# Two-layer modulated trunk: convolution and pooling mixers with gated feed-forward blocks

A Trainium2 kernel in Tile, and a series of changes to it. Each change is traced through the code, then its result is given.

The kernel runs 1024 tokens as two chunks, A and B, of 512 through a convolution layer and a pooling layer, each followed by a feed-forward block. Most weights other than those of the modulation arrive in "raw" tiles, are split into a high and a low F32R part in "w" tiles, and each product with them is three matmuls into PSUM banks of tag "mm" (six) or "ca" (two). `run_units` emits a list of units in order, and tasks for norms, taps and modulation are stepped between the products by a model clock. Modulation columns land in `mod` and `gains`, and x is updated in place with gated results. Data dependencies, slot order within each tag and a few manual edges order the engines.

## The inputs

The reference program's inputs, by name, type and shape:

~~~text
x: float32 [1, 1024, 1024]
c: float32 [1, 1024]
ada_w: float32 [2, 1024, 6144]
ada_b: float32 [2, 6144]
norm_mix_g: float32 [2, 1024]
norm_ffn_g: float32 [2, 1024]
conv_w1: float32 [1, 1024, 2048]
conv_b1: float32 [1, 2048]
conv_wdw: float32 [1, 31, 1024]
conv_bdw: float32 [1, 1024]
conv_ln_g: float32 [1, 1024]
conv_ln_b: float32 [1, 1024]
conv_w2: float32 [1, 1024, 1024]
conv_b2: float32 [1, 1024]
pool_w: float32 [1, 4, 256, 256]
pool_ls: float32 [1, 1024]
ffn_w_gate: float32 [2, 1024, 2816]
ffn_w_up: float32 [2, 1024, 2816]
ffn_w_down: float32 [2, 2816, 1024]
final_g: float32 [1024]
~~~

## The kernel

This version passes the check below. Parts that the changes do not touch are left out, as marked.

~~~python
import math
from contextlib import ExitStack, contextmanager
import concourse.bass as bass
import concourse.tile as tile
from concourse import mybir
from concourse.masks import make_identity
from concourse._compat import with_exitstack
F32 = mybir.dt.float32
F32R = mybir.dt.float32r
I32 = mybir.dt.int32
AF = mybir.ActivationFunctionType
ALU = mybir.AluOpType
MUL, ADD, SUB = ALU.mult, ALU.add, ALU.subtract
P = 128
D = 1024
S = 1024
KT = D // P
F = 2816
NF = F // P
DEPTH = 2
CW = 31
HALO = CW - 1
WINDOWS = (2, 4, 8, 16)
PHALO = max(WINDOWS) - 1
EPS = 1e-6
CHUNKS = ((0, 512), (512, 512))
CENTRED = (0, 2, 3, 1, 5, 6, 4, 7)
ENDS = ((0, 256), (256, 256))
GROUP = 2
W_BUFS = 9
RAW_BUFS = 4
ADA_BUFS = 2
BANKS = 6
HOLD = 1
FIRST = 4
SHARED = (5, 6)
HOLD_LN = 0
PHASED = (7,)
PH = 4
SHIFTS = 8
PHTAPS = 29
PHLEN = 135
OUT_B = 3
LOAD = {"load": 6.0, "late": 15.0, "settle": 8.0, "slow": 18.0, "next": 4.0}
AHEAD = 4
STRETCH = 1.35
LATER = 300
WARM = (22, 10, 6)
EARLY_X = 4
PREPARED = 120
PLAIN = 4
UNTIL = (16, 16, 20)
OUT_AT = 6
DELAY = {"stats": 2.75, "spread": 1.5}
DELAY_BEHIND = {"stats": 8, "spread": 4}
_COLS = {}
# ... lines 57 to 64 left out
NVEC = _n
class Chunk:
    def __init__(self, i):
        self.i = i
        self.t0, self.n = CHUNKS[i]
        self.width = HALO + self.n
PRICES = {
# ... lines 72 to 75 left out
class Engine:
    def __init__(self, eng, key, clock, prices, order):
        self.eng, self.key, self.clock, self.prices, self.order = eng, key, clock, prices, order
        self.spent = 0.0
    def price(self, name, n, scalars=0):
        fixed, each, scalar = self.prices.get(name, self.prices[""])
        return fixed + n * each + scalars * scalar
    def __getattr__(self, name):
        def issue(out, *args, **kw):
            n = math.prod(out.shape[1:])
            scalars = sum(1 for a in (*args, *kw.values()) if n > 1 and hasattr(a, "shape") and a.shape[-1] == 1)
            cost = self.price(name, n, scalars)
            self.clock[self.key] = max(self.clock[self.key], self.clock["PE"]) + cost
            self.spent += cost
            self.last = self.order(getattr(self.eng, name)(out, *args, **kw))
# ... lines 91 to 93 left out
def trunk(ctx, tc, xT, c, vec, ada, adan, w1, w2, wgu, wdn, wpl, wph, out):
# ... lines 95 to 97 left out
    V_ = Engine(nc.vector, "V", clock, PRICES["V"], lambda i: order(i))
    G_ = Engine(nc.gpsimd, "G", clock, PRICES["G"], lambda i: order(i))
    S_ = Engine(nc.scalar, "S", clock, PRICES["S"], lambda i: order(i))
# ... lines 101 to 104 left out
    def matmul(out, lhsT, rhs, start, stop, **kw):
        n = out.shape[-1]
        clock["PE"] += n / 2400 * (1 if rhs.dtype == F32R else 4) + 0.0025
        last_mm[0] = nc.tensor.matmul(out, lhsT, rhs, start=start, stop=stop, **kw).ins.name
    def order(ins):
        if behind[0] and last_mm[0] is not None:
            tc.add_manual_dep(ins.ins, last_mm[0], edge, reason="behind the products")
        return ins
    class Dma:
        def dma_start(self, *a):
            return order(nc.sync.dma_start(*a))
    sync = Dma()
    last_load = [None]
    def load_next(dst, src):
        d = nc.sync.dma_start(dst, src)
        if last_load[0] is not None:
            tc.add_manual_dep(d.ins, last_load[0], edge, reason="loads in order")
        last_load[0] = d.ins.name
    def either(n):
        now = clock["PE"]
        v, g = (max(clock[e], now) + engines[e].price("tensor_tensor", n) for e in "VG")
        return V_ if v <= g else G_
    cst = ctx.enter_context(tc.tile_pool(name="cst", bufs=1))
    slots = ctx.enter_context(tc.tile_pool(name="slots", bufs=2 * KT))
    wts = ctx.enter_context(tc.tile_pool(name="wts", bufs=W_BUFS))
    raws = ctx.enter_context(tc.tile_pool(name="raws", bufs=RAW_BUFS))
    tmp = ctx.enter_context(tc.tile_pool(name="tmp", bufs=2))
    ps = ctx.enter_context(tc.tile_pool(name="ps", bufs=BANKS, space=bass.MemoryType.PSUM))
    uid = [0]
    def nm(s):
        uid[0] += 1
        return f"{s}_{uid[0]}"
# ... lines 137 to 169 left out
    class Task:
        def __init__(self, gen, urgent=False, at=None):
            self.gen, self.done, self.urgent, self.until, self.mark = gen, False, urgent, 0.0, None
            tasks.insert(0 if urgent else len(tasks) if at is None else at, self)
        def step(self, e):
            if e != "V" or self.done or clock["PE"] < self.until and not forced[0]:
                return False
            try:
                if self.mark is None:
                    self.mark = clock["PE"] - V_.spent
                said = next(self.gen)
                if said == "wait":
                    return False
                if said in LOAD:
                    self.until = clock["PE"] + LOAD[said]
                elif said is not None:
                    self.until = (self.mark + V_.spent if self.urgent else max(clock["V"], clock["S"])) + (DELAY if self.urgent or not lax[0] else DELAY_BEHIND)[said]
                    self.mark = None
            except StopIteration:
                self.done = True
                tasks.remove(self)
            return True
    chunks = A, B = [Chunk(0), Chunk(1)]
    TMPW = max(n for _, n in CHUNKS)
    def slot(ch, name, dt=F32R):
        return slots.tile([P, ch.n], dt, tag=f"s{ch.i}", name=nm(name))
    def wslot(ch, name, dt=F32):
        return slots.tile([P, ch.width], dt, tag=f"u{ch.i}", name=nm(name), bufs=KT)
    def bank(name):
        return ps.tile([P, 512], F32, tag="mm", name=nm(name))
    def spare_bank(name):
        return ps.tile([P, 512], F32, tag="ca", name=nm(name), bufs=2)
    alt = [0]
    def output(name, spread):
        if spread:
            alt[0] += 1
            if alt[0] % 4 == 0:
                return spare_bank(name)
        return bank(name)
    def temp(n, name="t", bufs=0):
        t = tmp.tile([P, TMPW], F32, tag=name if bufs else "t", name=nm(name), bufs=bufs or 4)
        return t[:, :n]
    def window(n, name):
        t = tmp.tile([P, PHALO + TMPW], F32, tag="win", name=nm(name), bufs=3)
        return t[:, :n]
    cact = cst.tile([P, D], F32, name="cact")
    vecs = cst.tile([P, NVEC], F32, name="vecs")
    x = [[cst.tile([P, ch.n], F32, name=f"x_{ch.i}_{k}") for k in range(KT)] for ch in chunks]
    for k in range(KT):
        load_next(x[0][k], xT[:, k, 0 : A.n])
    crow = raws.tile([P, D], F32, tag="raw", name="crow")[0:1]
    nc.scalar.dma_start(crow, c)
    ones = cst.tile([P, P], F32, name="ones")
    V_.memset(ones, 1.0 / D)
    S_.activation(tmp.tile([P, 16], F32, tag="col0", name="first_act", bufs=1)[:, 0:1], ones[:, 0:1], AF.Silu)
    ident = cst.tile([P, P], F32, name="ident")
    make_identity(nc, ident)
    recip = cst.tile([P, PHALO], F32, name="recip")
    for t in range(PHALO):
        G_.memset(recip[:, t : t + 1], 1.0 / (t + 1))
    ccols = cst.tile([P, KT, 32], F32, name="ccols")
    quarters = cst.tile([P, 4], F32, name="quarters")
# ... lines 232 to 235 left out
    def V(name, j, n=1):
        b = _COLS[name] + j
        return vecs[:, b : b + n]
    mod = cst.tile([P, DEPTH * 6 * KT], F32, name="mod")
    gains = cst.tile([P, 4, DEPTH * KT], F32, name="gains")
    scale_m, scale_f, gate_m, gate_f = (gains[:, i] for i in range(4))
    uhalo = cst.tile([P, KT, HALO], F32, name="uhalo")
    phalo = uhalo[:, :, :PHALO]
    st = {}
    def ada_dot(w, l, j, k):
        b = (l * 6 + j) * KT + k
        V_.scalar_tensor_tensor(w, w, 1.0, cact, op0=MUL, op1=MUL, accum_out=mod[:, b : b + 1])
    def ada_load(src):
        w = raws.tile([P, D], F32, tag="ada", name=nm("adaw"), bufs=ADA_BUFS)
        sync.dma_start(w, src)
        return w
    def ada_task(l, js):
        def gen():
            todo = [(j, k) for j in js for k in range(KT)]
            ws = [ada_load(ada[(l * 6 + j) * KT + k]) for j, k in todo[:ADA_BUFS]]
            for i, (j, k) in enumerate(todo):
                yield "next" if lax[0] else "slow"
                ada_dot(ws.pop(0), l, j, k)
                if i + ADA_BUFS < len(todo):
                    j2, k2 = todo[i + ADA_BUFS]
                    ws.append(ada_load(ada[(l * 6 + j2) * KT + k2]))
                if k == KT - 1:
                    ada_post(l, j, 0, KT, G_)
                    ada_done.add((l, j))
        return Task(gen(), False, 0)
    ada_done = set()
    def ada_post(l, j, k, n, eng):
        b = (l * 6 + j) * KT + k
        m = mod[:, b : b + n]
        eng.tensor_tensor(m, m, V("ada_b", b, n), op=ADD)
        ada_gains(l, j, k, n, eng)
# ... lines 272 to 285 left out
    Q = D // 4
    def ada_columns(js):
        todo = [(j, k) for j in js for k in range(KT)]
        src = lambda j, k: adan[k, :, (j - 2) * D : (j - 1) * D]
        ws = [ada_load(src(*t)) for t in todo[:ADA_BUFS]]
        rows, done = None, iter(())
        for i, (j, k) in enumerate(todo):
            if i % ADA_BUFS == 0:
                yield "load" if i else "late"
                next(done, None)
                if k == 0:
                    acc = bank("ada")
                if rows is not None:
                    done, rows = columns_done(j - 1, rows, acc[:, Q : Q + KT]), None
                    next(done)
            w = ws.pop(0)
            for g in range(4):
                matmul(acc[32 * g : 32 * g + 32, :Q], ccols[:, k, :], w[:, g * Q : g * Q + Q], start=k == 0, stop=k == KT - 1)
            clock["PE"] -= 1.3
            if i % ADA_BUFS == ADA_BUFS - 1:
                ws += [ada_load(src(*t)) for t in todo[i + 1 : i + 1 + ADA_BUFS]]
            if k == KT - 1:
                rows = tmp.tile([P, Q], F32, tag="rows", name=nm("rows"), bufs=1)
                S_.copy(rows, acc[:, :Q])
        held_back.append((j, rows))
    held_back = []
    def columns_done(j, rows, cols):
        for h in range(2):
            matmul(cols[:, 4 * h : 4 * h + 4], rows[:, h * P : h * P + P], quarters, start=True, stop=True)
        yield
        m = mod[:, j * KT : (j + 1) * KT]
        V_.tensor_tensor(m.rearrange("p (q h) -> p q h", h=2), cols[:, :KT].rearrange("p (h q) -> p q h", h=2),
                         V("ada_b", j * KT, KT).rearrange("p (q h) -> p q h", h=2), op=ADD)
        ada_gains(0, j, 0, KT, G_)
        ada_done.add((0, j))
    def shift(l, j, k):
        b = (l * 6 + j) * KT + k
        return mod[:, b : b + 1]
    def load_weight(src, n=D, load=nc.sync.dma_start, summed=False, low=None):
        raw = raws.tile([P, D], F32, tag="raw", name=nm("raw"))[:, :n]
        as_src = lambda t: t if len(src.shape) == 2 else t.rearrange("p (a b) -> p a b", a=src.shape[1])
        load(as_src(raw), src)
        hi, lo = (wts.tile([P, D], F32R, tag="w", name=nm("w"))[:, :n] for _ in range(2))
        S_.copy(hi, raw)
# ... lines 330 to 336 left out
    def products(out, wt, k, act, first, last, o=0, n=None):
        wk = slice(k * P, (k + 1) * P)
        for i, (wp, a) in enumerate(((0, 0), (0, 1), (1, 0))):
            cols = act[a][:, o : o + n] if n else act[a]
            matmul(out, wt[wp][:, wk], cols, start=first and i == 0, stop=last and i == 2)
    def rsqrt(v, y, t):
        V_.tensor_scalar(y.bitcast(I32), v.bitcast(I32), 1, None, op0=ALU.logical_shift_right)
        V_.tensor_scalar(y.bitcast(I32), y.bitcast(I32), -1, 0x5F3759DF, op0=MUL, op1=ADD)
        yield
        for _ in range(3):
            V_.tensor_tensor(t, v, y, op=MUL)
            yield
            V_.scalar_tensor_tensor(t, t, -0.5, y, op0=MUL, op1=MUL)
            yield
            V_.scalar_tensor_tensor(y, t, 1.5, y, op0=ADD, op1=MUL)
            yield
    def mean_rsqrt(acc, n, keep=False, tag="col1"):
        count = n // P
        yield "stats"
        b = bank("var")
        for i in range(count):
            matmul(b[:, i : i + 1], acc[:, i * P : (i + 1) * P], ones[:, 0:1], start=True, stop=True)
        v, t = b[:, :count], b[:, 16 : 16 + count]
        V_.tensor_scalar(v, v, EPS, None, op0=ADD)
        col = tmp.tile([P, 16], F32, tag=tag, name=nm("col"), bufs=1)[:, :count]
        yield from rsqrt(v, col, t)
        yield "spread"
        r = spare_bank("rstd") if "taps_done" in st else bank("rstd")
        for i in range(count):
            matmul(r[:, i * P : (i + 1) * P], col[:, i : i + 1].broadcast_to([P, P]), ident, start=True, stop=True)
        r = r[:, :n]
        if not keep:
            return r
        held = temp(n, "ny", 2)
        S_.copy(held, r)
        return held
    class Squares:
        def __init__(self, ch, psum=False):
            self.ch, self.acc, self.psum = ch, None, psum
        def add(self, k):
            ch = self.ch
            if self.acc is None:
                self.acc = bank("acc") if self.psum else temp(ch.n, "acc", 2)
                S_.activation(self.acc, x[ch.i][k], AF.Square)
            else:
# ... lines 382 to 399 left out
    def xsub(ch, k, o, n):
        return x[ch.i][k][:, o : o + n]
    def rms(ch, keep=False):
        acc = yield from sum_sq(x[ch.i], ch.n)
        return (yield from mean_rsqrt(acc, ch.n, keep))
    def now(gen):
        while True:
            try:
                next(gen)
            except StopIteration as e:
                return e.value
    def modulated(ch, l, ffn, h, rstd, k):
        lk = l * KT + k
        t = temp(ch.n)
        sc = (scale_f if ffn else scale_m)[:, lk : lk + 1]
        sh = shift(l, 3 if ffn else 0, k)
        V_.scalar_tensor_tensor(t, x[ch.i][k], sc, rstd, op0=MUL, op1=MUL)
        hi, lo = h[k]
        S_.activation(hi, t, AF.Identity, bias=sh)
        V_.scalar_tensor_tensor(lo, t, sh, hi.bitcast(F32), op0=ADD, op1=SUB)
    def norm(ch, l, ffn, key, keep=False, squares=None):
        h = [(slot(ch, "hhi"), slot(ch, "hlo")) for _ in range(KT)]
        st[key] = h
        if squares is not None:
            rstd = yield from mean_rsqrt(squares.acc, ch.n, keep)
        else:
            rstd = yield from rms(ch, keep)
        for k in range(KT):
            modulated(ch, l, ffn, h, rstd, k)
            yield
    units = []
    reserve = [0]
    def unit(emit, *weights):
        units.append((weights, emit))
    class Own:
        def __init__(self, src):
            self.src = src
    def own(unit_):
        return unit_[0], tuple(Own(w) for w in unit_[1])
    def run_units(cap, early):
# ... lines 440 to 444 left out
        def ahead():
            held = sum(cost(w) for w in loaded) + used[0] + reserve[0]
            while queue and (held + cost(queue[0]) <= cap or not loaded or isinstance(queue[0], Pair) and all(
                    isinstance(w, Pair) and w.made is not None for w in loaded)):
                w = queue.pop(0)
                held += cost(w)
                if isinstance(w, Own):
                    loaded.append(load_weight(w.src, low=V_))
                else:
                    loaded.append(w.load() if isinstance(w, Pair) else load_weight(w, summed=True))
                if len(loaded) > 1:
                    break
        st["ahead"] = ahead
        for ws, emit in units:
            took = [0]
            def take():
                ahead()
                w = loaded.pop(0)
                took[0] += cost(w)
                used[0] += cost(w)
                return w
# ... lines 466 to 483 left out
    def conv_in(*todo):
        def emit(take):
            got = {}
            for each in todo:
                if each is None:
                    finish(T["norm_b"])
                    continue
                if callable(each):
                    each()
                    continue
                ch, p = each
                conv_u(ch, p)
                wts = got.setdefault(p, [])
                b = [bank("a"), bank("g")]
                for i in range(2):
                    if len(wts) == i:
                        wts.append(take())
                    for k in range(KT):
                        products(b[i], wts[i], k, st["h", ch.i][k], k == 0, k == KT - 1)
                        if k % 4 == 3:
                            pace()
                conv_glu(ch, p, *b)
                if ch.i == 0 and p not in PHASED:
                    T["taps", 0, p] = Taps(A, p)
        tiles = list(dict.fromkeys(e[1] for e in todo if isinstance(e, tuple)))
        unit(emit, *[w1[p, i] for p in tiles for i in range(2)])
    class Taps:
        def __init__(self, ch, p):
            self.ch, self.p, self.done, self.urgent = ch, p, False, False
            self.next, self.acc, self.part, self.busy = 0, None, None, 0
            tasks.append(self)
# ... lines 515 to 561 left out
    class Phased:
        def __init__(self, i):
            self.i, self.p = i, PHASED[i]
        def load(self):
            self.w = []
            for g in range(PH):
# ... lines 568 to 592 left out
        def back(self):
            b = bank("pz")
            cols = b.rearrange("p (s q) -> p q s", q=PH)
            for q in range(PH):
# ... lines 597 to 607 left out
            st["taps", 0][p] = True
    def centred(vs, mean, n):
        held = temp(n, "ny", 2)
        S_.copy(held, mean)
        for k in range(KT):
            if k % 3 == 1:
                G_.tensor_tensor(vs[k], vs[k], held, op=SUB)
            else:
                V_.tensor_tensor(vs[k], vs[k], mean, op=SUB)
        yield
    def silu_in_order(vs, rstd, hv, n):
        last = [None]
        def chained():
            if last[0] is not None:
                tc.add_manual_dep(V_.last.ins, last[0], edge, reason="as the products take them")
            last[0] = V_.last.ins.name
        def scaled(k):
            V_.tensor_tensor(vs[k], vs[k], rstd, op=MUL)
            chained()
            sw = temp(n)
            S_.activation(sw, vs[k], AF.Silu, bias=V("conv_ln_b", k), scale=V("conv_ln_g", k))
            return sw
        ahead = [scaled(0), scaled(1)]
        for k in range(KT):
            sw = ahead.pop(0)
            hi, lo = hv[k]
            if k % 2 == 0:
# ... lines 635 to 646 left out
    def layer_norm_silu(ch):
        n = ch.n
        vs = [st["u", ch.i, k][:, HALO:] for k in range(KT)]
        acc = temp(n, "acc", 2)
        for k in range(1, KT):
            while not (st["taps", ch.i][k - 1] and st["taps", ch.i][k]):
                yield "wait"
            V_.tensor_tensor(acc, vs[0] if k == 1 else acc, vs[k], op=ADD)
            yield
        yield "stats"
        b = bank("mean")
        matmul(b, ones, acc, start=True, stop=True)
        if ch.i == 0:
            yield from centred(vs, b, n)
        else:
            for k in range(KT):
                V_.tensor_tensor(vs[k], vs[k], b, op=SUB)
                yield
        acc = yield from sum_sq([vs[k] for k in CENTRED], n)
        rstd = yield from mean_rsqrt(acc, n)
        S_.activation(tmp.tile([P, 16], F32, tag="col0", name=nm("col"), bufs=1)[:, 0:1], acc[:, 0:1], AF.Silu)
        hv = [(slot(ch, "vhi"), slot(ch, "vlo")) for _ in range(KT)]
        if ch.i == 0:
            yield from silu_in_order(vs, rstd, hv, n)
            st["v", ch.i] = hv
            return
        for k in range(KT):
            V_.tensor_tensor(vs[k], vs[k], rstd, op=MUL)
            sw = temp(n)
            S_.activation(sw, vs[k], AF.Silu, bias=V("conv_ln_b", k), scale=V("conv_ln_g", k))
            hi, lo = hv[k]
            S_.copy(hi, sw)
            either(n).tensor_tensor(lo, sw, hi.bitcast(F32), op=SUB)
            yield
        st["v", ch.i] = hv
    def conv_out(ch, squares, then=None):
        def done(d, b):
            t = temp(ch.n)
            S_.activation(t, b, AF.Identity, bias=V("conv_b2", d))
            xs = x[ch.i][d]
            V_.scalar_tensor_tensor(xs, t, gate_m[:, d : d + 1], xs, op0=MUL, op1=ADD)
            squares.add(d)
        def emit_of(ds):
            def emit(take):
                wts = [take() for _ in ds]
                bs = [bank("y") for _ in ds]
                for k in range(KT):
                    for wt, b in zip(wts, bs):
                        products(b, wt, k, st["v", ch.i][k], k == 0, k == KT - 1)
                    if len(ds) > 1:
                        pace()
                for d, b in zip(ds, bs):
                    done(d, b)
            return emit
        for ds in [(0, 1, 2), *((d,) for d in range(3, KT))]:
            unit(emit_of(ds), *[w2[d] for d in ds])
            if then is not None and len(ds) > 1:
                unit(then)
    def pool_h(ch, l):
        hp = st["hp", ch.i] = [wslot(ch, "hp") for _ in range(KT)]
        for k in range(KT):
            if ch.i == 0:
                G_.memset(hp[k][:, :PHALO], 0.0)
            else:
                G_.tensor_copy(hp[k][:, :PHALO], phalo[:, k, :])
        n = ch.n
        rstd = yield from st.pop(("spread", ch.i))
        for k in range(KT):
            lk = l * KT + k
            t = temp(n)
            V_.scalar_tensor_tensor(t, x[ch.i][k], scale_m[:, lk : lk + 1], rstd, op0=MUL, op1=MUL)
            S_.activation(hp[k][:, PHALO : PHALO + n], t, AF.Identity, bias=shift(l, 0, k))
            yield
# ... lines 720 to 746 left out
    def pool_out(ch, l, pair):
        def emit(take):
            wt = take()
            for gi in range(2):
# ... lines 751 to 757 left out
                pace()
        unit(emit, wpl[pair])
    def update(ch, d, b, gate, l):
        xs = x[ch.i][d]
        V_.scalar_tensor_tensor(xs, b, gate[:, l * KT + d : l * KT + d + 1], xs, op0=MUL, op1=ADD)
# ... lines 763 to 786 left out
    def ffn_p2(ch, l, fs, pick):
        def emit(take):
            wd = [take() for _ in fs]
            gs = [st.pop(("g", ch.i, f)) for f in fs]
            step_ = 1 if pick or fs[-1] != NF - 1 else 4
            for d0 in range(0, KT, step_):
                ds = range(d0, d0 + step_)
                bs = [output("dn", pick) for _ in ds]
                for i, (g, wt) in enumerate(zip(gs, wd)):
                    for d, b in zip(ds, bs):
                        products(b, wt, d, g, i == 0, i == len(gs) - 1)
                for d, b in zip(ds, bs):
                    update(ch, d, b, gate_f, l)
                pace()
        return emit, tuple(wdn[l, f] for f in fs)
    def ffn(ch, l, pick, at_end=False, start=0, pend=None):
        us = []
        ends = [NF - n for n in range(0, NF - start, GROUP)][::-1]
        for f0, f1 in zip([start] + ends, ends):
            fs = list(range(f0, f1))
            for i, f in enumerate(fs):
                us.append(ffn_p1(ch, l, f, pick, l == 0 and f == 0))
                if i == (len(fs) - 1 if fs[-1] == NF - 1 else 0) and pend is not None:
                    us.append(pend)
            last = at_end and fs[-1] == NF - 1
            pend = ending(ch, l, fs) if last else ffn_p2(ch, l, fs, pick)
        us.append(pend)
        return us
    H = 256
    QUAD = D // 2
    LEFT, RIGHT = slice(0, H), slice(H, 2 * H)
    FRONT, BACK = slice(0, QUAD), slice(QUAD, D)
# ... lines 819 to 844 left out
    class Pair:
        def __init__(self, ch, l, f, which):
            self.ch, self.l, self.f, self.which, self.made = ch, l, f, which, None
        def load(self):
            self.raws, self.srcs = [], []
            for i in range(2):
                raw = raws.tile([P, D], F32, tag="raw", name=nm("raw"))
# ... lines 852 to 856 left out
        def prepare(self):
# ... lines 858 to 861 left out
            def halves(src, hi, lo):
                S_.copy(hi, src)
                V_.tensor_tensor(lo, src, f32(hi), op=SUB)
                return hi, lo
            def fresh():
                t = wts.tile([P, D], F32R, tag="w", name=nm("w"))
                return t[:, FRONT], t[:, BACK]
            def summed(src):
                return halves(src, *(wslot(other, n, F32R)[:, :QUAD] for n in ("shi", "slo")))
# ... lines 871 to 888 left out
    def low_by_dma(raw, hi, lo, src):
        S_.copy(hi, raw)
        S_.activation(lo, raw, AF.Copy, scale=-1.0)
        order(nc.gpsimd.dma_start(lo, src, accum_op=ADD))
        clock["G"] = max(clock["G"], clock["PE"]) + 1.0
    def quad(out, w, acts, first):
        for k, act in enumerate(acts):
            cols = slice(k * P, (k + 1) * P)
            for i, (wp, a) in enumerate(((0, 0), (0, 1), (1, 0))):
                matmul(out, w[wp][:, cols], act[a], start=first and k + i == 0, stop=k == len(acts) - 1 and i == 2, skip_group_check=True)
    class Downs:
        def __init__(self, ch, l, fs, dps):
            self.ch, self.l, self.fs, self.dps = ch, l, fs, dps
            self.todo = [d for dp in dps for d in (2 * dp, 2 * dp + 1)]
            self.tiles, self.raw = {}, None
        def fetch(self):
            if self.raw is None:
                self.raw = raws.tile([P, D], F32, tag="raw", name=nm("raw")).rearrange("p (f d) -> p f d", f=2)
                src = wdn[self.l, self.fs[0] : self.fs[0] + 2].rearrange("f p d -> p f d")[:, :, self.dps[0] * 2 * P : (self.dps[1] + 1) * 2 * P]
                nc.sync.dma_start(self.raw, src)
        def load(self, dp):
# ... lines 910 to 914 left out
            wt = wts.tile([P, D], F32R, tag="w", name=nm("w")).rearrange("p (s f d) -> p s f d", s=2, f=2)
# ... lines 916 to 919 left out
        def slot(self):
            d = self.todo.pop(0)
            self.load(d // 2)
            wt = self.tiles[d // 2]
            b = output("dn", True)
            for i, f in enumerate(self.fs):
                g = st["g", self.ch.i, f]
                for j, (wp, a) in enumerate(((0, 0), (0, 1), (1, 0))):
                    matmul(b, wt[:, wp, i, (d % 2) * P : (d % 2 + 1) * P], g[a], start=i + j == 0, stop=i == 1 and j == 2)
            update(self.ch, d, b, gate_f, self.l)
            if d % 2 == 0:
                self.load(d // 2 + 1)
            pace()
    def ffn_pair(ch, l, me, following, downs, later):
        def emit(take):
# ... lines 935 to 945 left out
            def down():
                if downs is not None and downs.todo:
                    downs.slot()
# ... lines 949 to 973 left out
            if later is not None:
                later.load(later.dps[0])
            pace()
            down()
# ... lines 978 to 997 left out
    def alone(downs):
        def emit(take):
            while downs.todo:
                downs.slot()
            reserve[0] = 0
        return emit, ()
    def ffn_mixed(ch, l, until, at_end=False):
        before = []
        for f in range(0, PLAIN, 2):
            before += [ffn_p1(ch, l, f, True, False), ffn_p1(ch, l, f + 1, True, False)]
            if f:
                before.insert(-1, own(ffn_p2(ch, l, [f - 2, f - 1], True)))
        mates = [Pair(ch, l, f, which) for f in range(PLAIN, until, 2) for which in range(2)]
        mine, theirs = [None] * len(mates), []
# ... lines 1012 to 1020 left out
        paired = [(lambda take: mates[0].prepare(), ())]
        for i, me in enumerate(mates):
            if i + 1 == len(mates):
                paired.append((lambda take: reserve.__setitem__(0, 2), ()))
            paired.append(ffn_pair(ch, l, me, mates[i + 1] if i + 1 < len(mates) else None, mine[i], (mine + [last])[i + 1]))
        paired.append((lambda take: last.load(last.dps[1]), ()))
        rest = ffn(ch, l, True, at_end, until, ffn_p2(ch, l, [until - 2, until - 1], True))
        rest[1:1] = [alone(last)]
        if not at_end:
            rest[4] = own(rest[4])
        return before, paired, rest
    def ending(ch, l, fs):
        def scaled(k, o, n, rstd, eng):
            xs = xsub(ch, k, o, n)
            eng.tensor_tensor(xs, xs, rstd, op=MUL)
            (nc.scalar if k % 2 else nc.sync).dma_start(out[:, k, ch.t0 + o : ch.t0 + o + n], xs)
        def normed(o, n, acc, last):
            steps = mean_rsqrt(acc, n, not last)
            for said in steps:
                if said in ("stats", "spread"):
                    yield
                if said == "spread":
                    break
            for k in range(KT):
                S_.activation(xsub(ch, k, o, n), xsub(ch, k, o, n), AF.Copy, scale=V("final_g", k))
            r = now(steps)
            if last:
                held = temp(n, "ny", 2)
                S_.copy(held, r)
            for k in range(KT):
                if k % 3 == 2 or not last:
                    scaled(k, o, n, held if last else r, G_)
                else:
                    scaled(k, o, n, r, V_)
                if not last and k % 2:
                    yield
        def emit(take):
            wd = [take() for _ in fs]
            gs = [st.pop(("g", ch.i, f)) for f in fs]
            behind_it = iter(())
            for s, (o, n) in enumerate(ENDS):
                acc = temp(n, "acc", 2)
                banks = {}
                for d in range(KT):
                    if d % 2 == 0:
                        banks = {q: bank("dn") for q in (d, d + 1)}
                        for i, (g, wt) in enumerate(zip(gs, wd)):
                            for q, b in banks.items():
                                products(b[:, :n], wt, q, g, i == 0, i == len(gs) - 1, o, n)
                    b = banks[d]
                    xs = xsub(ch, d, o, n)
                    V_.scalar_tensor_tensor(xs, b[:, :n], gate_f[:, l * KT + d : l * KT + d + 1], xs, op0=MUL, op1=ADD)
                    sq = temp(n) if d else acc
                    S_.activation(sq, xs, AF.Square)
                    if d:
                        V_.tensor_tensor(acc, acc, sq, op=ADD)
                    if d == 3 or d >= 6:
                        next(behind_it, None)
                    pace()
                for _ in behind_it:
                    pass
                behind_it = normed(o, n, acc, s == len(ENDS) - 1)
                next(behind_it)
            for _ in behind_it:
                pass
        return emit, tuple(wdn[l, f] for f in fs)
    def final(ch):
        acc = yield from sum_sq(x[ch.i], ch.n)
        rstd = yield from mean_rsqrt(acc, ch.n, True)
        for k in range(KT):
            xs = x[ch.i][k]
            V_.scalar_tensor_tensor(xs, xs, V("final_g", k), rstd, op0=MUL, op1=MUL)
            nc.sync.dma_start(out[:, k, ch.t0 : ch.t0 + ch.n], xs)
            yield
    spread_c = [bank("c") for _ in range(2)]
    for h in range(2):
        matmul(spread_c[h], ones[0:1, :], crow[:, h * 512 : h * 512 + 512], start=True, stop=True)
    idle = spare_bank("idle")
    def warm(count):
        for _ in range(count):
            matmul(idle[:, :P], ones, ones, start=True, stop=True)
    acc = temp(A.n, "acc", 2)
    for k in range(KT):
        sq = temp(A.n) if k else acc
        if k == KT - 1:
            V_.tensor_tensor(sq, x[0][k], x[0][k], op=MUL)
        else:
            S_.activation(sq, x[0][k], AF.Square)
            squared = S_.last.ins.name
        if k:
            V_.tensor_tensor(acc, acc, sq, op=ADD)
    summed = V_.last.ins.name
    for h in range(2):
        S_.activation(cact[:, h * 512 : h * 512 + 512], spread_c[h], AF.Silu, scale=float(D))
        tc.add_manual_dep(S_.last.ins, squared, edge, reason="behind the squares")
    load_next(vecs, vec)
    S_.activation(ccols[:, :, 0], V("c", 0, KT), AF.Silu)
    scale_b = cst.tile([P, KT], F32, name="scale_b")
    G_.tensor_scalar(scale_b, V("ada_b", KT, KT), 1.0, None, op0=ADD)
    G_.tensor_tensor(scale_b, scale_b, V("norm_mix_g", 0, KT), op=MUL)
    ada_m = ada.rearrange("(l j k) p d -> l k p j d", l=DEPTH, j=6)
    w1k = w1[0:FIRST].rearrange("a b p (k m) -> k p (a b) m", k=KT)
    def ada_pair(k):
        w = [wts.tile([P, D], F32, tag="w", name=nm("adaw")) for _ in range(2)]
        for j in (1, 0):
            load_next(w[j], ada_m[0, k][:, j, :])
        return w
    def behind_that(name, reason):
        tc.add_manual_dep(V_.last.ins, name, edge, reason=reason)
        return V_.last.ins.name
    def gain_of(k):
        S_.activation(scale_m[:, k : k + 1], mod[:, KT + k : KT + k + 1], AF.Identity, bias=scale_b[:, k : k + 1], scale=V("norm_mix_g", k))
    warm(WARM[0])
    b = bank("var")
    count = A.n // P
    for i in range(count):
        matmul(b[:, i : i + 1], acc[:, i * P : (i + 1) * P], ones[:, 0:1], start=True, stop=True)
    w = ada_pair(0)
    ada_dot(w[1], 0, 1, 0)
    at = behind_that(summed, "while the tensor engine sums")
    gain_of(0)
    v, t = b[:, :count], b[:, 16 : 16 + count]
    V_.tensor_scalar(v, v, EPS, None, op0=ADD)
    at = behind_that(at, "in order")
    col = tmp.tile([P, 16], F32, tag="col1", name=nm("col"), bufs=1)[:, :count]
    now(rsqrt(v, col, t))
    rooted = V_.last.ins.name
    warm(WARM[1])
    r = bank("rstd")
    for i in range(count):
        matmul(r[:, i * P : (i + 1) * P], col[:, i : i + 1].broadcast_to([P, P]), ident, start=True, stop=True)
    warm(WARM[2])
    rstd_a = temp(A.n, "ny", 2)
    h_a = st["h", 0] = [(slot(A, "hhi"), slot(A, "hlo")) for _ in range(KT)]
    fb = [bank("first") for _ in range(BANKS)] + [spare_bank("first") for _ in range(2 * FIRST - BANKS)]
    for k in range(KT + 1):
        if 0 < k < KT:
# ... lines 1158 to 1169 left out
        if k < KT:
# ... lines 1171 to 1185 left out
            else:
                first_hi = S_.last.ins.name
                raw = raws.tile([P, D], F32, tag="raw", name=nm("raw"))
                load_next(raw.rearrange("p (a b) -> p a b", a=2 * FIRST), w1k[0])
                wt = [wts.tile([P, D], F32R, tag="w", name=nm("w")) for _ in range(2)]
                S_.copy(wt[0], raw)
                S_.copy(rstd_a, r)
                tc.add_manual_dep(S_.last.ins, first_hi, edge, reason="the first tile reads the bank")
# ... lines 1194 to 1200 left out
    for i in range(2):
        early.append(load_weight(w1[FIRST, i], load=load_next))
        for k in range(EARLY_X + i, KT, 2):
            load_next(x[1][k], xT[:, k, B.t0 : B.t0 + B.n])
# ... lines 1205 to 1208 left out
    T = {}
    def put(name, gen, urgent=False):
        def emit(take):
            T[name] = Task(gen(), urgent)
        unit(emit)
    def need(*names):
        unit(lambda take: finish(*(T[n] for n in names)))
    def taps(ch, *ps):
        def emit(take):
            for p in ps:
                T["taps", ch.i, p] = Taps(ch, p)
        unit(emit)
    def ada_need(*names):
        def emit(take):
            while not all(n in ada_done for n in names):
                forced[0] = True
                t = T["ada", names[0][0]]
                e = "V"
                if not step(t, e):
                    raise RuntimeError("nothing moves")
            forced[0] = False
        unit(emit)
    def ada_first(take):
        T["ada", 0] = Task(ada_columns((2, 3, 4, 5)), False, 0)
        T["ada", 0].free = True
    unit(ada_first)
    def norm_first():
        squares = Squares(B, True)
        for k in range(KT):
            squares.add(k)
            yield
        yield "settle"
        yield from norm(B, 0, False, ("h", 1), squares=squares)
    unit(lambda take: T.__setitem__("norm_b", Task(norm_first(), True)))
    taps(A, *range(FIRST))
    for p in range(FIRST, SHARED[0]):
        conv_in((A, p))
    ph = Phased(0)
    conv_in(*[(A, p) for p in SHARED], None, *[(B, p) for p in SHARED])
    conv_in((A, KT - 1), ph.load, (B, KT - 1), ph.forward)
    put("ln_a", lambda: layer_norm_silu(A), True)
    rest = list(range(SHARED[0]))
    for p in rest[: len(rest) - HOLD - HOLD_LN]:
        conv_in((B, p))
        if p < 2:
            unit(lambda take, piece=(ph.conv, ph.back)[p]: piece())
    unit(lambda take: finish(T["ada", 0]))
    unit(lambda take: finish(*(T["taps", 0, p] for p in range(KT) if p not in PHASED)))
    for p in rest[len(rest) - HOLD - HOLD_LN : len(rest) - HOLD]:
        conv_in((B, p))
    need("ln_a")
    sq_a = Squares(A)
    conv_out(A, sq_a, lambda take: [now(columns_done(*g, bank("adac"))) for g in held_back])
    unit(lambda take: T.__setitem__("norm_a", Task(norm(A, 0, True, ("h", 0), squares=sq_a), True)))
    for p in rest[len(rest) - HOLD :]:
        conv_in((B, p))
    need("norm_a")
    unit(lambda take: stretch.__setitem__(0, STRETCH))
    unit(lambda take: T.__setitem__(("ada", 1), ada_task(1, range(6))))
    taps(B, *range(KT))
    put("ln_b", lambda: layer_norm_silu(B))
    fa = ffn(A, 0, False)
    for i, (e, ws) in enumerate(fa):
        if i == len(fa) - OUT_B:
            need("ln_b")
            sq_b = Squares(B)
            conv_out(B, sq_b)
            unit(lambda take: T.__setitem__("norm_bf", Task(norm(B, 0, True, ("h", 1), squares=sq_b), True)))
        unit(e, *ws)
    need("norm_bf")
    unit(lambda take: stretch.__setitem__(0, 1.0))
    def pool_stats(ch):
        acc = yield from sum_sq(x[ch.i], ch.n)
        steps = st["spread", ch.i] = mean_rsqrt(acc, ch.n, True, "col2")
        for said in steps:
            if said == "spread":
                break
            yield said
    def pool(ch):
        st["mx"] = True
        yield from pool_h(ch, 1)
        for k in range(KT):
            yield from pool_mixed(ch, k)
    unit(lambda take: (lax.__setitem__(0, True), st.__setitem__("taps_done", True)))
    def add(us):
        for e, ws in us:
            unit(e, *ws)
    def pooled(us, ch, out_at):
        if ch.i == 0:
            ada_need((1, 0), (1, 1), (1, 2))
        put(("pool", ch.i), lambda: pool(ch))
        for i, (e, ws) in enumerate(us):
            if i == out_at:
# ... lines 1302 to 1304 left out
                if ch.i == 0:
                    ada_need((1, 3), (1, 4), (1, 5))
                put(("nf", ch.i), lambda: norm(ch, 1, True, ("hn", ch.i), True))
            unit(e, *ws)
        need(("nf", ch.i))
        unit(lambda take: st.__setitem__(("h", ch.i), st["hn", ch.i]))
    def paired(ch, us):
        need(("T", ch.i))
        add(us)
    before, pairs, rest = ffn_mixed(B, 0, UNTIL[0])
    put(("T", 1), lambda: combined(B))
    add(before[:2])
    put(("stats", 0), lambda: pool_stats(A))
    add(before[2:])
    need(("stats", 0))
    paired(B, pairs)
    pooled(rest[:-1], A, OUT_AT)
    before, pairs, rest_a = ffn_mixed(A, 1, UNTIL[1])
    add(before[:1] + rest[-1:])
    put(("T", 0), lambda: combined(A))
    add(before[1:2])
    put(("stats", 1), lambda: pool_stats(B))
    add(before[2:])
    need(("stats", 1))
    paired(A, pairs)
    pooled(rest_a[:-1], B, OUT_AT)
    before, pairs, rest = ffn_mixed(B, 1, UNTIL[2], True)
    add(before[:1] + rest_a[-1:])
    put(("T", 1), lambda: combined(B))
    add(before[1:])
    put("final_a", lambda: final(A))
    paired(B, pairs)
    add(rest)
    run_units(W_BUFS, early)
def kernel(x, c, ada_w, ada_b, norm_mix_g, norm_ffn_g, conv_w1, conv_b1, conv_wdw, conv_bdw, conv_ln_g,
           conv_ln_b, conv_w2, conv_b2, pool_w, pool_ls, ffn_w_gate, ffn_w_up, ffn_w_down, final_g):
    import numpy as np
    import concourse.bacc as _bacc
    from concourse.bass_utils import run_bass_kernel_spmd as _run
    A = lambda a: np.ascontiguousarray(np.asarray(a))
    rows = lambda a: np.asarray(a).reshape(-1, P)
    vec = np.concatenate([rows(v) for v in (
        ada_b, norm_mix_g, norm_ffn_g, conv_b1, conv_bdw, conv_ln_g, conv_ln_b, conv_b2, c, pool_ls, final_g, conv_wdw)])
    def tiles(w, f):
        w = np.asarray(w)
        return w.reshape(w.shape[0] // P, P, f, P).transpose(2, 1, 0, 3).reshape(f, P, -1)
# ... lines 1351 to 1376 left out
    for name, a in arrays.items():
        feed[f"in_{name}_dram"] = a
        args.append(nc.dram_tensor(f"in_{name}_dram", a.shape, mybir.dt.from_np(a.dtype), kind="ExternalInput").ap())
    args.append(nc.dram_tensor("out_0_dram", (P, KT, S), F32, kind="ExternalOutput").ap())
# ... lines 1381 to 1386 left out
~~~

## The check

Each version is built for the chip and then run in the instruction-level simulator with its race detector on. The run must end, and the outputs must be finite and agree with the reference within bounds. A version can fail by a data race (a PSUM bank conflict among them), a semaphore race, a deadlock, NaN or inf, wrong values, a read of memory that it has not written, or a refusal by the build. The simulator fills memory that was never written with NaN and refuses most reads of bytes that still belong to an earlier tile. Tile gives a tile its slot at its first write; tiles of one tag take their slots in the order in which the code first writes them, while other ready work may be reordered; a deadlock over slots is found when the kernel is built.

## Change 1, to the kernel above

~~~diff
--- before.py
+++ after.py
@@ -31,10 +31,10 @@
 RAW_BUFS = 4
 ADA_BUFS = 2
 BANKS = 6
-HOLD = 1
+HOLD = 0
 FIRST = 4
 SHARED = (5, 6)
-HOLD_LN = 0
+HOLD_LN = 1
 PHASED = (7,)
 PH = 4
 SHIFTS = 8
@@ -698,7 +698,8 @@
                 for d, b in zip(ds, bs):
                     done(d, b)
             return emit
-        for ds in [(0, 1, 2), *((d,) for d in range(3, KT))]:
+        n = 2 if ch.i else 3
+        for ds in [range(n), *((d,) for d in range(n, KT))]:
             unit(emit_of(ds), *[w2[d] for d in ds])
             if then is not None and len(ds) > 1:
                 unit(then)
@@ -1027,7 +1028,8 @@
         rest = ffn(ch, l, True, at_end, until, ffn_p2(ch, l, [until - 2, until - 1], True))
         rest[1:1] = [alone(last)]
         if not at_end:
-            rest[4] = own(rest[4])
+            for i in (4, 5, -1):
+                rest[i] = own(rest[i])
         return before, paired, rest
     def ending(ch, l, fs):
         def scaled(k, o, n, rstd, eng):
@@ -1229,7 +1231,7 @@
             forced[0] = False
         unit(emit)
     def ada_first(take):
-        T["ada", 0] = Task(ada_columns((2, 3, 4, 5)), False, 0)
+        T["ada", 0] = Task(ada_columns((2, 3, 4)), False, 0)
         T["ada", 0].free = True
     unit(ada_first)
     def norm_first():
@@ -1258,13 +1260,20 @@
         conv_in((B, p))
     need("ln_a")
     sq_a = Squares(A)
-    conv_out(A, sq_a, lambda take: [now(columns_done(*g, bank("adac"))) for g in held_back])
+    gates = ada_columns((5,))
+    def spread_held(take):
+        now(columns_done(*held_back.pop(), bank("adac")))
+    def gates_ahead(take):
+        spread_held(take)
+        next(gates)
+    conv_out(A, sq_a, gates_ahead)
+    unit(lambda take: next(gates))
     unit(lambda take: T.__setitem__("norm_a", Task(norm(A, 0, True, ("h", 0), squares=sq_a), True)))
     for p in rest[len(rest) - HOLD :]:
         conv_in((B, p))
     need("norm_a")
+    unit(lambda take: next(gates))
     unit(lambda take: stretch.__setitem__(0, STRETCH))
-    unit(lambda take: T.__setitem__(("ada", 1), ada_task(1, range(6))))
     taps(B, *range(KT))
     put("ln_b", lambda: layer_norm_silu(B))
     fa = ffn(A, 0, False)
@@ -1274,7 +1283,12 @@
             sq_b = Squares(B)
             conv_out(B, sq_b)
             unit(lambda take: T.__setitem__("norm_bf", Task(norm(B, 0, True, ("h", 1), squares=sq_b), True)))
+        if i == GROUP + 1:
+            unit(spread_held)
+            unit(lambda take: T.__setitem__(("ada", 1), ada_task(1, range(6))))
         unit(e, *ws)
+        if i < GROUP:
+            unit(lambda take: next(gates, None))
     need("norm_bf")
     unit(lambda take: stretch.__setitem__(0, 1.0))
     def pool_stats(ch):
~~~

The change moves the last held `conv_in` of chunk B ahead of `need("ln_a")`, regroups `conv_out` for B, owns more `rest` units, and steps `ada_columns((5,))` by hand, starting `ada_task` later. Two things are to be checked: whether the calls of `next(gates)` and `spread_held` complete `gate_f` before `update` first reads it, and whether the bank `acc` kept open between those calls leaves enough "mm" slots.

`gates` walks eight entries and yields before entries 0, 2, 4 and 6. The call in `gates_ahead` only loads two tiles. The calls after `conv_out`, after `need("norm_a")` and after unit 0 of `fa` each multiply two and load two. The fifth, after unit 1, multiplies the last two, copies `rows` and appends `(5, rows)`; `next(gates, None)` absorbs the end. Entry `(4, rows)` was popped earlier in `gates_ahead`, before `norm_a`. `ffn` emits columns 0, 1, 2 and then `ffn_p2` of [0, 1], so the first `update` is unit 3, and `unit(spread_held)` stands before it, with only the unit that starts `ada_task` between them. `gate_f` is complete there.

`acc` is written from the second call to the fifth and holds one of six "mm" slots. With `var` and `rstd` of `norm_a` that makes three. By data, its release waits for "ada" tiles, `ccols` and the single "rows" slot, already read by `spread_held`; none of these is itself a bank. `ada_task` starts after the fifth call, so each "ada" pair is freed by products written before the next pair's loads. The two-column first unit of `conv_out` for B asks for fewer "w" slots and banks than A's three, and an owned weight still opens with one "raw" and two "w" tiles in `load_weight`.

Verdict: it passes the check.

Result: the version passed the check.

## Change 2, on top of change 1

~~~diff
--- before.py
+++ after.py
@@ -41,7 +41,7 @@
 PHTAPS = 29
 PHLEN = 135
 OUT_B = 3
-LOAD = {"load": 6.0, "late": 15.0, "settle": 8.0, "slow": 18.0, "next": 4.0}
+LOAD = {"load": 6.0, "late": 15.0, "settle": 8.0, "mean": 6.0, "slow": 18.0, "next": 4.0}
 AHEAD = 4
 STRETCH = 1.35
 LATER = 300
@@ -182,6 +182,8 @@
                     return False
                 if said in LOAD:
                     self.until = clock["PE"] + LOAD[said]
+                    if said == "mean":
+                        self.mark = None
                 elif said is not None:
                     self.until = (self.mark + V_.spent if self.urgent else max(clock["V"], clock["S"])) + (DELAY if self.urgent or not lax[0] else DELAY_BEHIND)[said]
                     self.mark = None
@@ -350,12 +352,18 @@
             yield
             V_.scalar_tensor_tensor(y, t, 1.5, y, op0=ADD, op1=MUL)
             yield
-    def mean_rsqrt(acc, n, keep=False, tag="col1"):
+    def warm(count):
+        if count:
+            idle = spare_bank("idle")
+            for _ in range(count):
+                matmul(idle[:, :P], ones, ones, start=True, stop=True)
+    def mean_rsqrt(acc, n, keep=False, tag="col1", warmed=0):
         count = n // P
         yield "stats"
         b = bank("var")
         for i in range(count):
             matmul(b[:, i : i + 1], acc[:, i * P : (i + 1) * P], ones[:, 0:1], start=True, stop=True)
+        warm(warmed)
         v, t = b[:, :count], b[:, 16 : 16 + count]
         V_.tensor_scalar(v, v, EPS, None, op0=ADD)
         col = tmp.tile([P, 16], F32, tag=tag, name=nm("col"), bufs=1)[:, :count]
@@ -364,6 +372,7 @@
         r = spare_bank("rstd") if "taps_done" in st else bank("rstd")
         for i in range(count):
             matmul(r[:, i * P : (i + 1) * P], col[:, i : i + 1].broadcast_to([P, P]), ident, start=True, stop=True)
+        warm(warmed)
         r = r[:, :n]
         if not keep:
             return r
@@ -417,11 +426,11 @@
         hi, lo = h[k]
         S_.activation(hi, t, AF.Identity, bias=sh)
         V_.scalar_tensor_tensor(lo, t, sh, hi.bitcast(F32), op0=ADD, op1=SUB)
-    def norm(ch, l, ffn, key, keep=False, squares=None):
+    def norm(ch, l, ffn, key, keep=False, squares=None, warmed=0):
         h = [(slot(ch, "hhi"), slot(ch, "hlo")) for _ in range(KT)]
         st[key] = h
         if squares is not None:
-            rstd = yield from mean_rsqrt(squares.acc, ch.n, keep)
+            rstd = yield from mean_rsqrt(squares.acc, ch.n, keep, warmed=warmed)
         else:
             rstd = yield from rms(ch, keep)
         for k in range(KT):
@@ -698,8 +707,7 @@
                 for d, b in zip(ds, bs):
                     done(d, b)
             return emit
-        n = 2 if ch.i else 3
-        for ds in [range(n), *((d,) for d in range(n, KT))]:
+        for ds in [(0, 1, 2), *((d,) for d in range(3, KT))]:
             unit(emit_of(ds), *[w2[d] for d in ds])
             if then is not None and len(ds) > 1:
                 unit(then)
@@ -1097,10 +1105,6 @@
     spread_c = [bank("c") for _ in range(2)]
     for h in range(2):
         matmul(spread_c[h], ones[0:1, :], crow[:, h * 512 : h * 512 + 512], start=True, stop=True)
-    idle = spare_bank("idle")
-    def warm(count):
-        for _ in range(count):
-            matmul(idle[:, :P], ones, ones, start=True, stop=True)
     acc = temp(A.n, "acc", 2)
     for k in range(KT):
         sq = temp(A.n) if k else acc
@@ -1268,7 +1272,7 @@
         next(gates)
     conv_out(A, sq_a, gates_ahead)
     unit(lambda take: next(gates))
-    unit(lambda take: T.__setitem__("norm_a", Task(norm(A, 0, True, ("h", 0), squares=sq_a), True)))
+    unit(lambda take: T.__setitem__("norm_a", Task(norm(A, 0, True, ("h", 0), squares=sq_a, warmed=10), True)))
     for p in rest[len(rest) - HOLD :]:
         conv_in((B, p))
     need("norm_a")
~~~

The change gives each `warm` call with a non-zero count its own `idle` tile, lets `mean_rsqrt` issue warming products for `norm_a`, adds a "mean" entry, and restores the three-column first unit of `conv_out` for B. Two things are to be checked: whether each `idle` tile gets and frees one of the two "ca" slots in write order, and whether the warming products leave the banks `b` and `r` intact.

`warm` now has one definition, and each call with a non-zero count makes one "ca" tile that only its own loop writes and nothing reads. In the printed lines the write order is three startup `idle` tiles (22, 10 and 6 products), two `first` banks (2 * 4 - 6), then two `idle` tiles of ten products from `norm_a`. Each `idle` ends with its last product, whose operands are only `ones`, so its slot passes on in that order. `norm_a` stands behind `need("ln_a")`, which needs every column of A, so both `first` banks have been read by then. The other printed callers keep `warmed=0`, and `if count:` then makes no tile.

In `norm_a`, `b` and `r` are "mm" tiles, since "taps_done" is set in `st` later. Six "mm" and two "ca" tiles of 512 F32 are 2048 bytes each, eight separate banks. The Trainium skill's PSUM page states that a first matmul clears written-bits only in its own bank, so `var` and `rstd` stay intact.

No printed line yields "mean". `conv_out` for B takes columns (0, 1, 2) and five singles, with six of nine "w" slots and three banks.

Verdict: it passes the check.

Result: the version passed the check.

## Change 3, to the kernel above

~~~diff
--- before.py
+++ after.py
@@ -41,7 +41,7 @@
 PHTAPS = 29
 PHLEN = 135
 OUT_B = 3
-LOAD = {"load": 6.0, "late": 15.0, "settle": 8.0, "slow": 18.0, "next": 4.0}
+LOAD = {"load": 6.0, "late": 15.0, "settle": 8.0, "mean": 6.0, "slow": 18.0, "next": 4.0}
 AHEAD = 4
 STRETCH = 1.35
 LATER = 300
@@ -182,6 +182,8 @@
                     return False
                 if said in LOAD:
                     self.until = clock["PE"] + LOAD[said]
+                    if said == "mean":
+                        self.mark = None
                 elif said is not None:
                     self.until = (self.mark + V_.spent if self.urgent else max(clock["V"], clock["S"])) + (DELAY if self.urgent or not lax[0] else DELAY_BEHIND)[said]
                     self.mark = None
@@ -653,7 +655,7 @@
                 yield "wait"
             V_.tensor_tensor(acc, vs[0] if k == 1 else acc, vs[k], op=ADD)
             yield
-        yield "stats"
+        yield "stats" if ch.i else "mean"
         b = bank("mean")
         matmul(b, ones, acc, start=True, stop=True)
         if ch.i == 0:
@@ -698,7 +700,8 @@
                 for d, b in zip(ds, bs):
                     done(d, b)
             return emit
-        for ds in [(0, 1, 2), *((d,) for d in range(3, KT))]:
+        n = 2 if ch.i else 3
+        for ds in [range(n), *((d,) for d in range(n, KT))]:
             unit(emit_of(ds), *[w2[d] for d in ds])
             if then is not None and len(ds) > 1:
                 unit(then)
~~~

The change has `layer_norm_silu` yield a fixed "mean" delay for chunk A, with `Task.step` clearing `mark`, and makes the first unit of `conv_out` two columns wide for chunk B. Two things are to be checked: whether `step` handles "mean" so that `ln_a` resumes with `acc` complete, and whether the regrouped units of `conv_out` still cover every column within the `wts` and bank slots.

`layer_norm_silu` for A writes `acc` in seven adds, k = 1 to 7, and only then reaches `yield "stats" if ch.i else "mean"`. "mean" is a key of `LOAD` with 6.0, so `Task.step` takes the first branch, sets `self.until = clock["PE"] + 6.0` and clears `mark`. The next step that passes the clock test sets `mark` afresh, so the later "stats" of `mean_rsqrt` finds a number in it. The second branch, whose tables `DELAY` and `DELAY_BEHIND` lack "mean", is not entered for it. The delay moves where `matmul(b, ones, acc, start=True, stop=True)` is emitted; its read of `acc` is a tracked dependency on all seven adds.

For B the groups are `range(2)` and the singles 2 to 7, eight columns; for A `range(3)` and 3 to 7, also eight. Each unit lists `w2[d] for d in ds` and `emit` takes one weight per d, so the counts agree. Two columns hold four of nine "w" slots and two of six banks, less than A's six and three. `squares.add(d)` still runs from 0 to 7.

Verdict: it passes the check.

Result: the version passed the check.

## Change 4, on top of change 2

~~~diff
--- before.py
+++ after.py
@@ -662,7 +662,7 @@
                 yield "wait"
             V_.tensor_tensor(acc, vs[0] if k == 1 else acc, vs[k], op=ADD)
             yield
-        yield "stats"
+        yield "stats" if ch.i else "mean"
         b = bank("mean")
         matmul(b, ones, acc, start=True, stop=True)
         if ch.i == 0:
@@ -707,7 +707,8 @@
                 for d, b in zip(ds, bs):
                     done(d, b)
             return emit
-        for ds in [(0, 1, 2), *((d,) for d in range(3, KT))]:
+        n = 2 if ch.i else 3
+        for ds in [range(n), *((d,) for d in range(n, KT))]:
             unit(emit_of(ds), *[w2[d] for d in ds])
             if then is not None and len(ds) > 1:
                 unit(then)
@@ -1036,8 +1037,7 @@
         rest = ffn(ch, l, True, at_end, until, ffn_p2(ch, l, [until - 2, until - 1], True))
         rest[1:1] = [alone(last)]
         if not at_end:
-            for i in (4, 5, -1):
-                rest[i] = own(rest[i])
+            rest[4] = own(rest[4])
         return before, paired, rest
     def ending(ch, l, fs):
         def scaled(k, o, n, rstd, eng):
@@ -1105,6 +1105,10 @@
     spread_c = [bank("c") for _ in range(2)]
     for h in range(2):
         matmul(spread_c[h], ones[0:1, :], crow[:, h * 512 : h * 512 + 512], start=True, stop=True)
+    idle = spare_bank("idle")
+    def warm(count):
+        for _ in range(count):
+            matmul(idle[:, :P], ones, ones, start=True, stop=True)
     acc = temp(A.n, "acc", 2)
     for k in range(KT):
         sq = temp(A.n) if k else acc
~~~

The change adds the "mean" delay for chunk A, narrows the first unit of `conv_out` for B, owns only `rest[4]`, and again defines the startup `idle` tile and `warm` beside the earlier helper. Two things are to be checked: whether the fewer owned units fit the `raws` and `wts` slots, and whether every `idle` tile written by `warm` frees its "ca" slot before later `spare_bank` tiles need it.

`own` changes only how `run_units` loads a weight: `load_weight(w.src, low=V_)` in place of `summed=True`. Both forms open with one "raw" tile and two "w" tiles, so owning only `rest[4]` asks for no more of these. Those units also come long after `norm_a`.

The two `def warm` statements bind one local name of `trunk`, and the startup one, reached later, wins. It writes the single startup `idle`. `mean_rsqrt` calls `warm(warmed)` twice, and `norm_a` passes `warmed=10`. The writers of `idle` are thus 22 + 10 + 6 products at startup and twenty more inside `norm_a`, so its "ca" slot cannot be released before them.

Tag "ca" has two slots. `idle` holds one, the first spare bank of `fb` takes the other, and the second spare bank has none. The `(a b)` order of `w1k` suggests that the two spare banks are the two halves of column 3, which `conv_glu` takes together, so the first cannot give up its slot before the second is written. The second therefore waits for `idle`, which waits for the products in `norm_a`. `norm_a` needs the squares from `conv_out` of A, that needs `ln_a`, and `layer_norm_silu` needs the taps of all eight columns. One of the first four columns needs the bank that has no slot. The circle is closed and the build deadlocks.

Verdict: it deadlocks.

Result: the version deadlocked.

~~~text
DeadlockException: Deadlock detected!
Tile first_41_265 (needed by I-291, InstMatmult from kernel.py::108) is waiting for a slot of tag 'ca' of pool 'ps' (bufs=2); all of that tag's slots are held by first_40_264, idle_3_143.
Tile w_69_443 (needed by I-445, InstTensorTensor from kernel.py::90) is waiting for a slot of tag 'w' of pool 'wts' (bufs=9); all of that tag's slots are held by w_44_273, w_45_274, w_50_316, w_51_317, w_56_358, w_57_359, w_62_400, w_63_401, w_68_442.
Tile acc_110_659 (needed by I-660, InstActivation from kernel.py::90) is waiting for a slot of tag 'mm' of pool 'ps' (bufs=6); all of that tag's slots are held by first_34_258, first_35_259, first_36_260, first_37_261, first_38_262, first_39_263.
If the tiles on a line above must be live at the same time, raise bufs= for their tag or give some of them another tag.
[cut]
~~~

## Change 5, to the kernel above

~~~diff
--- before.py
+++ after.py
@@ -1229,7 +1229,7 @@
             forced[0] = False
         unit(emit)
     def ada_first(take):
-        T["ada", 0] = Task(ada_columns((2, 3, 4, 5)), False, 0)
+        T["ada", 0] = Task(ada_columns((2, 3, 4)), False, 0)
         T["ada", 0].free = True
     unit(ada_first)
     def norm_first():
~~~

The change drops index 5 from the list of modulation groups that `ada_first` hands to `ada_columns`, leaving 2, 3 and 4. Two things are to be checked: whether the rows left in `held_back` are spread before `norm_a` reads the gains they feed, and whether every layer-0 column of `mod` and `gains` that `modulated` and `update` read is written first.

`ada_columns((2, 3, 4))` walks 24 entries. Groups 2 and 3 are spread inside it by `columns_done(j - 1, rows, ...)` when the next group begins. After the loop j is 4, so `held_back` receives `(4, rows)`. The `then` unit of `conv_out(A, ...)` runs `columns_done` on it, and the `norm_a` task is created after all units of `conv_out`. The shift of group 3 and the scale of group 4 that `modulated` reads are therefore written in time, as is `gate_m` of group 2 for `conv_out`.

Group 5 of layer 0 has no writer left. The startup pairs load j = 1 and 0, `columns_done` now sees 2, 3 and 4, and `ada_task` is called only with layer 1. No printed line calls `ada_gains(0, 5, ...)`, so columns 0 to 7 of `gate_f`, part of `gains`, stay unwritten. `ada_need` names only layer-1 pairs, so nothing holds the read back. `ffn(A, 0, False)` emits columns 0, 1, 2 and then `ffn_p2` of [0, 1]; its first `update` reads `gate[:, l * KT + d : l * KT + d + 1]` with l = 0, d = 0, bytes of `gains` that were never written.

Verdict: it reads memory that it has not written, or goes out of bounds.

Result: the version read memory that it had not written, or went out of bounds.

~~~text
RuntimeError: Attempt to read data for sbuf tensor gains_137 (id: 32) accessed memory that's uninitialized
~~~
